# A change to a kernel

A Trainium2 kernel in raw Bass. Each change is traced through the code before it is run; then its result is given, and at the end why.

## The inputs

From the reference program:

~~~python
D_MODEL = 2048
BATCH = 1
SEQ = 256
DEPTH = 1
HEAD_DIM = 128
N_HEADS_DSA = 8
N_HEADS_MOBA = 8
KV_LATENT = 256
IDX_HEADS = 16
IDX_DIM = 64
DSA_TOPK_MAX = 256
MOBA_BLOCK = 256
MOBA_TOPK_MAX = 3
N_MEM = 256
N_HEADS_MEM = 4
D_FF = -(-8 * D_MODEL // (3 * 256)) * 256
ATTN_Q_BLOCK = 128
MOBA_Q_BLOCK = 64
DSA_WIDTH = N_HEADS_DSA * HEAD_DIM
MOBA_WIDTH = N_HEADS_MOBA * HEAD_DIM
MEM_WIDTH = N_HEADS_MEM * HEAD_DIM
SPLIT_SIZES = (DSA_WIDTH, KV_LATENT, IDX_HEADS * IDX_DIM, IDX_DIM, IDX_HEADS,
               MOBA_WIDTH, MOBA_WIDTH, MOBA_WIDTH, D_MODEL, D_MODEL)
IN_WIDTH = sum(SPLIT_SIZES)
ALPHA = (2.0 * DEPTH) ** 0.25
BETA = (8.0 * DEPTH) ** -0.25
LN_EPS = 1e-5
D_MIX = D_MODEL
D_FOURIER = D_MIX // 2
N_FOURIER_GROUPS = 4
FOURIER_GROUP = D_FOURIER // N_FOURIER_GROUPS
D_MLSTM = D_MIX - D_FOURIER
N_MLSTM_HEADS = 4
HEAD_V = D_MLSTM // N_MLSTM_HEADS
HEAD_QK = HEAD_V // 2
D_QK = N_MLSTM_HEADS * HEAD_QK
N_GATES = 4 * N_MLSTM_HEADS
CHUNK = 64
def setup_inputs(seed=0):
    out = dict(first_inputs(seed))
    for name, value in second_inputs(seed + 1).items():
        if name != "x":
            out[name + "_2"] = value
    return out
def setup_inputs(seed=0):
    import zlib
    import numpy as np
    out = dict(_drawn_inputs(seed))
    spreads = {}
    factors = {'b_gate': 8.0,
     'kv_norm_g': 8.0,
     'idx_k_norm_g': 8.0,
     'idx_k_norm_b': 8.0,
     'norm1_w_2': 8.0,
     'mlstm_norm_w_2': 28.144,
     'norm2_w_2': 8.0,
     'b_conv_2': 8.0,
     'norm_f_w_2': 7.681}
    for name, (base, spread) in spreads.items():
        noise = np.random.default_rng([zlib.crc32(name.encode()), seed]).standard_normal(out[name].shape)
        drawn = base * np.exp(spread * noise) if base else spread * noise
        out[name] = __import__('jax').numpy.asarray(drawn.astype(out[name].dtype))
    for name, factor in factors.items():
        out[name] = (out[name] * factor).astype(out[name].dtype)
    return out
~~~

## The kernel

This version passes the check below. Parts that the changes do not touch are left out, as marked.

~~~python
from contextlib import ExitStack
import numpy as np
import concourse.bass as bass
from concourse import mybir
F32 = mybir.dt.float32
F32R = mybir.dt.float32r
BF16 = mybir.dt.bfloat16
I32 = mybir.dt.int32
ALU = mybir.AluOpType
ACT = mybir.ActivationFunctionType
AX_X = mybir.AxisListType.X
P = 128
S = 256
T = S // P
D = 2048
KT = D // P
# ... lines 17 to 19 left out
LATENT = 256
IDX_HEADS = 16
IDX_DIM = 64
# ... lines 23 to 28 left out
ADA = 6 * D // P
# ... lines 30 to 45 left out
TILES = [("latent", 3), ("q_idx", 8), ("v_moba", 8), ("w_uk", 1), ("w_uv", 1),
         ("qk", 24), ("gate_a", 16), ("gates", 32), ("out1", 16), ("k_mem", 4), ("q_mem", 4), ("v_mem", 4), ("o_mem", 4), ("up1", 8 * FC), ("down1", FT),
         ("lstm_gates", 1), ("lstm_q", 4), ("lstm_k", 4), ("lstm_v", 8), ("lstm_o", 8), ("fourier", 8), ("out2", 16),
         ("up2", 8 * FC), ("down2", FT)]
CHUNKS = [("latent", 1), ("q_idx", 2), ("v_moba", 2), ("w_uk", 2), ("w_uv", 2),
          ("qk", 6), ("gate_a", 4), ("gates", 12), ("k_mem", 1), ("q_mem", 1), ("v_mem", 1), ("up1", 2 * FC), ("lstm_gates", 1), ("lstm_q", 1), ("lstm_k", 1),
          ("lstm_v", 2), ("lstm_o", 2), ("fourier", 2), ("up2", 2 * FC)]
WIDE = [("out1", 16), ("o_mem", 4), ("down1", FT), ("out2", 16), ("down2", FT)]
COLS = [("b_gate", 2 * KT), ("b_ada", ADA), ("norm1", KT), ("norm2", KT), ("norm_m", 8), ("w_conv", 3 * 2 * FT),
        ("b_conv", 2 * FT), ("slope", HEADS)]
def starts(parts):
    found, n = {}, 0
    for name, size in parts:
        found[name] = n
        n += size
    return found, n
AT, G = starts(TILES)
CH, _ = starts(CHUNKS)
SRC, _ = starts(WIDE)
COL, NCOL = starts(COLS)
# ... lines 66 to 71 stand in the diff
        self.eng, self.sem, self.n, self.i, self.per = eng, sem, 0, None, 0
    def mark(self, ins):
        ins.then_inc(self.sem, 1)
        self.n += 1
    def wait(self):
        self.eng.wait_ge(self.sem, at(self.n, self.i, self.per))
    def enter(self, i, per):
        self.i, self.per, self.n0 = i, per, self.n
    def leave(self, turns):
        assert self.n - self.n0 == self.per, (self.n - self.n0, self.per)
        self.i, self.n = None, self.n0 + turns * self.per
def at(first, i=None, per=0):
    return first if i is None else i * per + first
def two_blocks(nc, x, xt, memt, stream, w_ada, cols, rows, ln_g, ln_b, norm_f, c_row, gate_bias, dft, out, max_store, gate_store):
    with ExitStack() as ctx:
        def sem(name):
            return ctx.enter_context(nc.semaphore(name))
        place = [16512]
        def sb(name, shape, dt=F32, offset=None):
            here = place[0] if offset is None else offset
            if offset is None:
# ... lines 93 to 95 left out
        raw = [sb(f"raw{s}", [P, D]) for s in range(4)]
        whi = sb("whi", [P, 4, 1024], F32R)
        wlo = sb("wlo", [P, 4, 1024], F32R)
# ... lines 99 to 105 left out
        res = sb("res", [P, T, D])
# ... lines 107 to 113 left out
        gate_row = sb("gate_row", [P, D], F32, at_xhi + 8192)
        gamma = sb("gamma", [P, D], F32, at_xlo)
        beta = sb("beta", [P, D], F32, at_xlo + 8192)
# ... lines 117 to 119 left out
        vall = sb("vall", [P, T, D], F32, at_pool + 32768)
        xT = sb("xT", [P, KT, S], F32, at_pool + 32768)
# ... lines 122 to 125 left out
        ckv = sb("ckv", [P, T, LATENT], F32, at_pool)
        kw = sb("kw", [P, T, IDX_DIM + IDX_HEADS], F32, at_pool + 2048)
        kn = sb("kn", [P, T, 2 * IDX_DIM], F32, at_pool + 3072)
        kc = sb("kc", [P, T, IDX_DIM], F32, at_pool + 4096)
        ksq = sb("ksq", [P, T, IDX_DIM], F32, at_pool + 4608)
# ... lines 131 to 134 left out
        wi = sb("wi", [P, T, IDX_HEADS], F32, at_res + 14400)
# ... lines 136 to 148 left out
        cb = sb("cb", [P, D])
        ada = [sb(f"ada{s}", [P, D]) for s in range(2)]
        gate_a = sb("gate_a", [P, KT, S], F32, place[0] - 2 * 4 * D)
# ... lines 152 to 160 left out
        row = sb("row", [P, LATENT + 2 * IDX_DIM])
# ... lines 162 to 174 left out
        gates_in_rows = [gate_row, sb("gate_row2", [P, D], F32, at_pool2 + 20480)]
        xn = sb("xn", [P, T, D], F32, at_pool)
# ... lines 177 to 190 left out
        gbias = sb("gbias", [P, 1], F32, at_pool2 + 31936)
        lx = sb("lx", [P, 768], F32, at_pool)
        le = sb("le", [P, 768], F32, at_pool + 3072)
        lp = sb("lp", [P, 768], F32, at_pool + 6144)
        lh = sb("lh", [P, T, DV], F32, at_pool + 9216)
        fy = sb("fy", [P, 2, 2 * S], F32, at_pool)
        l_squares = sb("l_squares", [P, DV], F32, at_pool + 13312)
        g_in = sb("g_in", [LH, 2, S], F32, at_pool)
        g_fo = sb("g_fo", [LH, 2, S], F32, at_pool + 2048)
        g_e = sb("g_e", [LH, 2, S], F32, at_pool + 4096)
        g_sum = sb("g_sum", [LH, 2, S], F32, at_pool + 6144)
        g_a = sb("g_a", [LH, 2, S], F32, at_pool + 8192)
        g_max = sb("g_max", [LH, 2, S], F32, at_pool + 11264)
        g_m = sb("g_m", [LH, 2, S], F32, at_pool + 13312)
        iota_i = sb("iota_i", [P, 384], I32, at_pool)
        ps = ctx.enter_context(nc.psum_tensor("ps", [P, 8, 512], F32))
        def var(n, t=0, w=1):
            return small[:, 2 * n + t:2 * n + t + w]
        def rstd(n, t=0, w=1):
# ... lines 210 to 216 stand in the diff
        weights_used = sem("weights_used")
        pair_read = [sem(f"pair_read{p}") for p in range(2)]
        x_landed = sem("x_landed")
        xT_landed = [sem(f"xT_landed{q}") for q in range(4)]
        mem_landed = sem("mem_landed")
        mhi_ready = sem("mhi_ready")
        mlo_ready = sem("mlo_ready")
        consts_landed = sem("consts_landed")
        late_landed = sem("late_landed")
        cb_landed = sem("cb_landed")
        cb_ready = sem("cb_ready")
        ln_landed = sem("ln_landed")
        ada_landed = [sem(f"ada_landed{s}") for s in range(2)]
        ada_used = sem("ada_used")
        built = sem("built")
        xT_done = sem("xT_done")
        xhi_ready = sem("xhi_ready")
        xlo_ready = sem("xlo_ready")
        shi_ready = sem("shi_ready")
# ... lines 236 to 299 left out
        f_second = sem("f_second")
        f_read = sem("f_read")
        mix_f = sem("mix_f")
        gate_tiles_ready = sem("gate_tiles_ready")
        gate_landed = sem("gate_landed")
        l_max_landed = sem("l_max_landed")
        max_stored = sem("max_stored")
        gate_stored = sem("gate_stored")
        out_ready = sem("out_ready")
        out_landed = sem("out_landed")
        act_order = sem("act_order")
        dve_order = sem("dve_order")
        def through(g, half=2):
            return 2 * g + half
        def pair(c):
            return ps[:, 2 * (c % 2):2 * (c % 2) + 2, :].rearrange("p b n -> p (b n)")
        def reads(c):
            return c // 2 + 1
        def bank_of(h):
            return (2 * (CH["fourier"] + h // 2) + h % 2) % 4
# ... lines 320 to 330 stand in the diff
                    sp.dma_start(raw[s][:], stream[at(s + 4, i, 4)]).then_inc(raw_landed[s], 16)
            for g in range(G // 4 * 4, G):
                sp.wait_ge(lo_ready, 2 * (g - 4) + 2)
                sp.dma_start(raw[g % 4][:], stream[g]).then_inc(raw_landed[g % 4], 16)
            for n in range(2 * T):
                t, cut = n // 2, slice(D // 2 * (n % 2), D // 2 * (n % 2) + D // 2)
                sp.wait_ge(out_ready, n + 1)
                sp.dma_start(out[t * P:(t + 1) * P, cut], xn[:, t, cut]).then_inc(out_landed, 16)
            sp.wait_ge(out_landed, 16 * 2 * T)
        @block.gpsimd
        def _(pool):
            pool.memset(ident[:], 0.0).then_inc(built, 1)
            pool.memset(ones[:], 1.0).then_inc(built, 1)
            pool.memset(zeros[:], 0.0).then_inc(built, 1)
            pool.memset(expo[:], -0.5).then_inc(built, 1)
            pool.memset(causal[:], 0.0).then_inc(built, 1)
            pool.wait_ge(built, 5)
            pool.affine_select(out=ident[:], in_=ident[:], compare_op=ALU.not_equal, fill=1.0, base=0,
                               pattern=[[-1, P]], channel_multiplier=1).then_inc(built, 1)
            for q0, c0, c1 in ((0, 0, 128), (128, 128, 384)):
# ... lines 351 to 363 left out
            def ada_turns(n0, turns, per):
                with pool.Fori(0, turns) as i:
                    for s in range(per):
                        pool.wait_ge(ada_used, at(n0 + s - 1, i, per))
                        pool.wait_ge(built, 11)
                        pool.dma_start(ada[s % 2][:], w_ada[at(n0 + s, i, per)]).then_inc(ada_landed[s % 2], 16)
# ... lines 370 to 393 left out
            pool.wait_ge(max_stored, 16)
            pool.dma_start(l_max[:].rearrange("p h n -> p (h n)"),
                           max_store.rearrange("h n -> (h n)").rearrange("(o n) -> o n", o=1).partition_broadcast(P))\
                .then_inc(l_max_landed, 16)
            for n in range(10, 14):
                power(n, 2)
            pool.wait_ge(gate_tiles_ready, 1)
            for n in range(2):
                pool.dma_start(gate_store[n:n + 1].rearrange("o (k q) -> (o k) q", q=P), gate_tiles[:, n]).then_inc(gate_stored, 16)
            pool.wait_ge(gate_stored, 32)
            pool.wait_ge(weights_used, through(AT["out2"] - 1))
            gate_rows(0)
            power(14, 1)
            power(15, 1)
            pool.wait_ge(f_second, LH)
            pool.wait_ge(l_p, LH)
            gate_rows(1)
            power(16, 1)
            power(17, 1)
# ... lines 413 to 430 stand in the diff
                        act.wait_ge(weights_used, at(h - 3, i, 2 * per))
# ... lines 432 to 438 stand in the diff
                for b in range(b0, b1):
                    act.wait_ge(xT_done, 8 * (n - 2) + b + 1)
                    act.activation(blocks_of(xhi, n, b), ps[:, bank + b].rearrange("p (k t) -> p k t", k=2), ACT.Copy)\
                       .then_inc(xhi_ready, 1)
            def x_upper_modulated(n, shift):
                act.wait_ge(mod_ready, n - 3)
                for b in range(8):
                    if b % 2 == 0:
                        act.wait_ge(xT_done, 8 * (n - 2) + b + 1)
                        if b >= 2:
                            act.wait_ge(xlo_ready, 8 * (n - 1) + b - 1)
                        for f in range(2):
                            k = 2 * b + f
                            order.mark(act.activation(modulated[:, 0, S * f:S * f + S], ps[:, b, S * f:S * f + S], ACT.Identity,
                                                      bias=mod[:, shift + k:shift + k + 1], scale=scale_col[:, k:k + 1]))
                        order.wait()
                    else:
                        act.wait_ge(odd_modulated, 4 * (n - 4) + b // 2 + 1)
                    act.activation(blocks_of(xhi, n, b), modulated[:, b % 2].rearrange("p (k t) -> p k t", k=2), ACT.Copy)\
                       .then_inc(xhi_ready, 1)
            def read_out(c, g, dst, func=ACT.Copy, half=2, i=None, per=0):
                act.wait_ge(weights_used, at(through(g, half), i, 2 * per))
                if i is not None:
                    params_in_place()
                act.activation(dst, pair(c), func).then_inc(pair_read[c % 2], 1)
            def read_out_rows(c, g, dst, func=ACT.Copy, half=2):
                act.wait_ge(weights_used, through(g, half))
                act.activation(dst, ps[:, 2 * (c % 2):2 * (c % 2) + 2, :], func).then_inc(pair_read[c % 2], 1)
# ... lines 467 to 479 stand in the diff
            act.wait_ge(pair_read[CH["latent"] % 2], reads(CH["latent"]))
            for t in range(T):
                act.activation(idx_r[:, t, 0:LATENT], ckv[:, t], ACT.Square, accum_out=misc(t)).then_inc(ck_squared, 1)
            upper(g0 + 4)
            upper(g0 + 5)
            act.dma_start(cb[:], c_row.partition_broadcast(P)).then_inc(cb_landed, 16)
            act.wait_ge(small_T, 1)
            act.activation(ckhi[:].rearrange("p c t -> p (c t)"), ps[:, 4], ACT.Copy).then_inc(ckhi_ready, 1)
            act.wait_ge(small_T, 2)
            act.activation(kiT[:], ps[:, 5, 0:S], ACT.Copy).then_inc(ki_ready, 1)
            for g in range(AT["q_idx"] + 2, AT["q_idx"] + 8):
                upper(g + 1)
                if g in (AT["q_idx"] + 3, AT["q_idx"] + 7):
                    c = CH["q_idx"] + (g > AT["q_idx"] + 3)
                    read_out(c, g, tiles4(qi, 4 * (c - CH["q_idx"])))
                if g == AT["q_idx"] + 5:
                    act.wait_ge(cb_landed, 16)
                    act.activation(cb[:], cb[:], ACT.Silu).then_inc(cb_ready, 1)
            for n in range(8):
                g = AT["v_moba"] + n
                upper(g + 1)
                for h in (2 * n, 2 * n + 1):
# ... lines 502 to 504 left out
                    act.activation(idx_r[:, h % 2], ps[:, 4 + h % 4], ACT.Relu, scale=IDX_DIM ** -0.5).then_inc(idx_relu, 1)
# ... lines 506 to 517 left out
            with act.Fori(0, 3) as i:
                for s in range(8):
                    upper(g0 + s + 1, i, 8)
                    if s % 4 == 3:
                        read_out(CH["qk"] + s // 4, g0 + s, qk[:, bass.ds(at(s - 3, i, 8), 4)].rearrange("p k t -> p (k t)"),
                                 i=i, per=8)
            g0, c0 = AT["gate_a"], CH["gate_a"]
            with act.Fori(0, 2) as i:
                for q in range(4):
                    g = g0 + 2 * q
                    for j in range(2):
                        act.activation(qs[:, j], qk[:, at(8 * j + q, i, 4)], ACT.Copy).then_inc(qv_ready, 1)
                        act.activation(vs[:, j], vall[:, :, bass.ds(at(1024 * j + HD * q, i, 4 * HD), HD)], ACT.Copy)\
                           .then_inc(qv_ready, 1)
                    upper(g + 1, i, 8)
                    for j in range(2):
                        for t, (k0, k1) in enumerate(((0, 128), (128, 384))):
                            act.wait_ge(att_max, at(4 * q + 2 * j + t + 1, i, 16))
                            act.activation(att_e[:, j, k0:k1], att_s[:, j, k0:k1], ACT.Exp, bias=misc(8 + 2 * j + t),
                                           accum_out=misc(12 + 2 * j + t)).then_inc(att_exp, 1)
                    upper(g + 2, i, 8)
                    for j in range(2):
                        act.wait_ge(att_T, at(2 * q + j + 1, i, 8))
                        act.activation(att_pT[:, j], ps[:, 6 + j, 0:384], ACT.Copy).then_inc(att_pT_ready, 1)
                    if q % 2 == 1:
                        c = c0 + q // 2
                        read_out(c, g + 1, gate_a[:, bass.ds(at(2 * q - 2, i, 8), 4)].rearrange("p k t -> p (k t)"), i=i, per=8)
# ... lines 545 to 563 left out
            def wide_start(name, n_ln=None):
                act.wait_ge(weights_used, through(AT[name] - 1))
                if n_ln is not None:
                    act.dma_start(gamma[:], ln_g[n_ln:n_ln + 1].partition_broadcast(P)).then_inc(ln_landed, 16)
                    act.dma_start(beta[:], ln_b[n_ln:n_ln + 1].partition_broadcast(P)).then_inc(ln_landed, 16)
            def first_turn(src, hi=shi):
                for s in range(4):
                    act.activation(hi[:, s], src[:, s], ACT.Copy).then_inc(shi_ready, 1)
            def later_turns(name, src, n0, turns, hi=shi):
                g0 = AT[name] + 4 * n0
                def turn(i):
                    for s in range(4):
                        act.activation(hi[:, s], src[:, at(4 * n0 + s, i, 4)], ACT.Copy).then_inc(shi_ready, 1)
# ... lines 577 to 582 left out
            def squares(src, counts, centred, rows=(0, 1), dst=None):
                for t in rows:
                    act.wait_ge(mean_ready if centred else res_ready, counts[t])
                    bias = misc(2 + t) if centred else 0.0
                    act.activation(ps[:, 4 * t:4 * t + 4].rearrange("p b n -> p (b n)") if dst is None else dst[:], src[:, t],
# ... lines 588 to 596 left out
            def mem_upper(part):
                act.wait_ge(mem_landed, 16 * part + 16)
                for q in range(2):
                    k = 8 * part + 4 * q
                    act.activation(mhi[:, k:k + 4], mem_part[:, 4 * q:4 * q + 4], ACT.Copy).then_inc(mhi_ready, 1)
# ... lines 602 to 637 left out
            for h in range(HEADS_MEM):
                act.wait_ge(m_T, h + 1)
                act.activation(mem_pT[:, h], ps[:, spare + h % 2], ACT.Copy).then_inc(m_pT, 1)
# ... lines 641 to 644 left out
            for h in range(HEADS_MEM):
                act.wait_ge(m_o, h + 1)
                act.activation(shi[:, h], ps[:, 4 + h, 0:S], ACT.Copy).then_inc(shi_ready, 1)
# ... lines 648 to 685 left out
            for n in range(8):
                upper(g0 + n + 1)
                if n % 4 == 3:
# ... lines 689 to 692 left out
                    for t in range(T):
                        ins = act.activation(lv[:, t, 2 * (n // 4):2 * (n // 4) + 2, 0:DV],
                                             ps[:, 2 * (c % 2) + t].rearrange("p (h v) -> p h v", h=2), ACT.Copy)
# ... lines 696 to 704 left out
            for n in range(4):
# ... lines 706 to 717 left out
                else:
# ... lines 719 to 721 left out
                    act.activation(uf_late[:], ps[:, 2 * (c % 2) + 1], ACT.Copy).then_inc(uf_copied, 1)
            for h in range(4):
# ... lines 724 to 726 left out
                act.activation(fa_late[:, h % 2], ps[:, bank_of(h), S:2 * S], ACT.Copy).then_inc(f_copied, 1)
                if h == 1:
                    l_squared(LH - 1)
            for h in range(4):
# ... lines 731 to 733 left out
                act.activation(fy[:, h % 2], ps[:, bank_of(h)], ACT.Copy).then_inc(f_read, 1)
                ends = ps[:, bank_of(h), 0:2 * P + 2].rearrange("p (f k) -> p f k", f=2)[:, :, P // 2:P + 1:P // 2]
                act.activation(mixT[:, 2 * h:2 * h + 2, 0:P + 1:P], ends, ACT.Copy).then_inc(f_read, 1)
# ... lines 737 to 768 left out
                        silu_of_first(i)
            for s in range(4):
                upper(AT["down2"] - 4 + s + 1)
                if s == 0:
                    middle_tap(0, FC - 1)
                if s == 2:
                    silu_of_first(FC - 1)
            act.wait_ge(conv_done, FC)
            first_turn(hid, dhi)
            middle_tap(1, FC - 1)
            g0 = AT["down2"]
            upper(g0 + 1)
            wide_start("down2")
            act.dma_start(gamma[:], norm_f.partition_broadcast(P)).then_inc(ln_landed, 16)
            for s in range(1, 4):
                upper(g0 + s + 1)
            later_turns("down2", hid, 1, FC - 2, dhi)
            act.wait_ge(conv_done, FC + 1)
            later_turns("down2", hid, FC - 1, 1, dhi)
            squares(res, (12, 13), False)
# ... lines 789 to 800 stand in the diff
                dve.wait_ge(xhi_ready, b + 1)
                dve.tensor_tensor(blocks_of(xlo, 1, b), xT[:, 2 * b:2 * b + 2], blocks_of(xhi, 1, b).bitcast(F32), ALU.subtract)\
                   .then_inc(xlo_ready, 1)
            def x_rest(n, src=None, shift=None, b0=0, b1=8, bank=0):
                for b in range(b0, b1):
                    if src is not None and b % 2 == 0:
                        odd = b + 1
                        dve.wait_ge(xT_done, 8 * (n - 2) + odd + 1)
                        if b >= 2:
                            dve.wait_ge(xlo_ready, 8 * (n - 1) + b)
                        for f in range(2):
                            k = 2 * odd + f
                            ins = dve.tensor_scalar(modulated[:, 1, S * f:S * f + S], ps[:, odd, S * f:S * f + S],
                                                    scale_col[:, k:k + 1], mod[:, shift + k:shift + k + 1], ALU.mult, ALU.add)
                        ins.then_inc(odd_modulated, 1)
                    dve.wait_ge(xhi_ready, 8 * (n - 1) + b + 1)
                    full = ps[:, bank + b] if src is None else src[:, b % 2]
                    dve.tensor_tensor(blocks_of(xlo, n, b), full.rearrange("p (k t) -> p k t", k=2),
                                      blocks_of(xhi, n, b).bitcast(F32), ALU.subtract)\
                       .then_inc(xlo_ready, 1)
            def modulation(n, i=None, per=0):
                slot = n % 2
                dve.wait_ge(ada_landed[slot], at(16 * (n // 2 + 1), i, 8 * per))
# ... lines 824 to 836 stand in the diff
            dve.wait_ge(weights_used, through(g0 + 2))
            dve.wait_ge(built, 11)
            order.mark(dve.tensor_copy(kw[:], ps[:, 0:2, LATENT:wide_n]))
            dve.tensor_copy(ckv[:], ps[:, 0:2, 0:LATENT]).then_inc(pair_read[0], 1)
            dve.wait_ge(ck_squared, 2)
            dve.tensor_scalar(var(0, 0, 2), misc(0, 2), 1.0 / LATENT, LN_EPS, ALU.mult, ALU.add).then_inc(var_ready, 1)
            order.wait()
            order.mark(dve.tensor_reduce(misc(2, 2), kw[:, :, 0:IDX_DIM], AX_X, ALU.add))
            order.wait()
            order.mark(dve.tensor_scalar(misc(4, 2), misc(2, 2), -1.0 / IDX_DIM, None, ALU.mult))
            order.wait()
            for t in range(T):
                order.mark(dve.tensor_scalar(kc[:, t], kw[:, t, 0:IDX_DIM], misc(4 + t), None, ALU.add))
            order.wait()
            order.mark(dve.tensor_tensor(ksq[:], kc[:], kc[:], ALU.mult))
            order.wait()
            order.mark(dve.tensor_reduce(misc(6, 2), ksq[:], AX_X, ALU.add))
            order.wait()
            dve.tensor_scalar(var(1, 0, 2), misc(6, 2), 1.0 / IDX_DIM, LN_EPS, ALU.mult, ALU.add).then_inc(var_ready, 1)
            order.mark(dve.tensor_scalar(wi[:], kw[:, :, IDX_DIM:IDX_DIM + IDX_HEADS], IDX_HEADS ** -0.5, None, ALU.mult))
# ... lines 857 to 859 left out
            for t in range(T):
                dve.scalar_tensor_tensor(out=ckv[:, t], in0=ckv[:, t], scalar=rstd(0, t), in1=row[:, 0:LATENT],
                                         op0=ALU.mult, op1=ALU.mult).then_inc(ck_ready, 1)
            dve.wait_ge(rstd_ready, 2)
            for t in range(T):
                order.mark(dve.scalar_tensor_tensor(out=kc[:, t], in0=kc[:, t], scalar=rstd(1, t),
                                                    in1=row[:, LATENT:LATENT + IDX_DIM], op0=ALU.mult, op1=ALU.mult))
            order.wait()
            for t in range(T):
                for n in range(2):
                    dve.tensor_tensor(kn[:, t, IDX_DIM * n:IDX_DIM * n + IDX_DIM], kc[:, t],
                                      row[:, LATENT + IDX_DIM:LATENT + 2 * IDX_DIM], ALU.add).then_inc(kn_ready, 1)
            rest(g0 + 5)
            dve.wait_ge(ckhi_ready, 1)
            dve.tensor_tensor(cklo[:].rearrange("p c t -> p (c t)"), ps[:, 4], ckhi[:].rearrange("p c t -> p (c t)").bitcast(F32),
                              ALU.subtract).then_inc(cklo_ready, 1)
# ... lines 876 to 898 left out
            dve.wait_ge(idx_added, IDX_HEADS)
# ... lines 900 to 934 left out
            with dve.Fori(0, 2) as i:
                order.enter(i, 24)
                for q in range(4):
# ... lines 938 to 943 left out
                    for j in range(2):
# ... lines 945 to 949 left out
                        for t, (k0, k1) in enumerate(((0, 128), (128, 384))):
                            dve.tensor_reduce(misc(8 + 2 * j + t), att_s[:, j, k0:k1], AX_X, ALU.max, negate=True)\
                               .then_inc(att_max, 1)
                    for j in range(2):
# ... lines 954 to 956 left out
                        for t, (k0, k1) in enumerate(((0, 128), (128, 384))):
                            dve.tensor_scalar(att_e[:, j, k0:k1], att_e[:, j, k0:k1], misc(12 + 2 * j + t), None, ALU.mult)\
# ... lines 959 to 963 left out
                    for j in range(2):
                        dve.wait_ge(att_ohi, at(2 * q + j + 1, i, 8))
                        dve.tensor_tensor(olo[:, at(8 * j + q, i, 4)], ps[:, 4 + j, 0:S],
                                          ohi[:, at(8 * j + q, i, 4)].bitcast(F32), ALU.subtract).then_inc(att_free, 1)
                order.leave(2)
            def first_turn(name, src, hi=shi, lo=slo):
                for s in range(4):
                    dve.wait_ge(shi_ready, SRC[name] + s + 1)
                    dve.tensor_tensor(lo[:, s], src[:, s], hi[:, s].bitcast(F32), ALU.subtract).then_inc(slo_ready, 1)
            def rests_of_first_turn(name, ada0=None):
                for s in range(4):
                    rest(AT[name] + s + 1)
                    if ada0 is not None and s in (1, 2):
                        modulation(ada0 + s - 1)
            def later_turns(name, src, n0, turns, ada0=None, hi=shi, lo=slo):
                g0, k0 = AT[name] + 4 * n0, SRC[name] + 4 * n0
                def turn(i):
                    for s in range(4):
                        dve.wait_ge(shi_ready, at(k0 + s + 1, i, 4))
                        dve.tensor_tensor(lo[:, s], src[:, at(4 * n0 + s, i, 4)], hi[:, s].bitcast(F32), ALU.subtract)\
                           .then_inc(slo_ready, 1)
                        rest(g0 + s + 1, i, 4)
                        if ada0 is not None and s in (1, 2):
# ... lines 987 to 1009 left out
            def add_rows(n, g):
                for t in range(T):
# ... lines 1012 to 1019 left out
                    dve.tensor_scalar(misc(2 + t), misc(t), -1.0 / D, None, ALU.mult).then_inc(mean_ready, 1)
            def norm_rows(n, job, beside=None):
                dve.wait_ge(ln_landed, 32 * (n + 1))
                for t in range(T):
                    dve.wait_ge(sq_ready, 2 * n + t + 1)
                    dve.tensor_scalar(var(job + t), misc(4 + t), 1.0 / D, LN_EPS, ALU.mult, ALU.add).then_inc(var_ready, 1)
                    order.mark(dve.scalar_tensor_tensor(out=res[:, t], in0=res[:, t], scalar=misc(2 + t), in1=gamma[:],
                                                        op0=ALU.add, op1=ALU.mult))
                    if beside is not None:
# ... lines 1029 to 1031 left out
                    for d0, d1 in ((0, D),) if t == 0 else ((0, D // 2), (D // 2, D)):
                        dve.scalar_tensor_tensor(out=res[:, t, d0:d1], in0=res[:, t, d0:d1], scalar=rstd(job + t),
                                                 in1=beta[:, d0:d1], op0=ALU.mult, op1=ALU.add).then_inc(res_ready, 1)
            def rms_rows(squared, job, last=False):
                for t in range(T):
                    dve.wait_ge(sq_ready, squared + t + 1)
                    dve.tensor_scalar(var(job + t), misc(4 + t), 1.0 / D, RMS_EPS, ALU.mult, ALU.add).then_inc(var_ready, 1)
                    dve.wait_ge(rstd_ready, job + t + 1)
                    if last:
                        for d0 in (0, D // 2):
                            cut = slice(d0, d0 + D // 2)
# ... lines 1043 to 1059 left out
            def mem_rest(part):
                for q in range(2):
                    k = 8 * part + 4 * q
                    dve.wait_ge(mhi_ready, 2 * part + q + 1)
                    dve.tensor_tensor(mlo[:, k:k + 4], mem_part[:, 4 * q:4 * q + 4], mhi[:, k:k + 4].bitcast(F32), ALU.subtract)\
# ... lines 1065 to 1100 left out
            for h in range(HEADS_MEM):
                dve.wait_ge(shi_ready, SRC["o_mem"] + h + 1)
                dve.tensor_tensor(slo[:, h], ps[:, 4 + h, 0:S], shi[:, h].bitcast(F32), ALU.subtract).then_inc(slo_ready, 1)
# ... lines 1104 to 1108 left out
            def up_tiles(it, i=None):
                g, c = g0 + 8 * it, c0 + 2 * it
                for s in range(8):
                    rest(g + s + 1, i, 8)
                    if s == 7:
                        if i is None:
# ... lines 1115 to 1156 left out
            order.mark(dve.scalar_tensor_tensor(out=g_fo[:], in0=g_fo[:], scalar=0.0, in1=g_e[:], op0=ALU.min, op1=ALU.subtract))
# ... lines 1158 to 1162 left out
            order.mark(dve.tensor_tensor(g_a[:], g_in[:], g_sum[:], ALU.subtract))
# ... lines 1164 to 1172 left out
            def exponents(h):
                dve.wait_ge(l_max_landed, 16)
                for d, st, t0, t1, c0 in BLOCKS:
                    n = 8 * d + 4 * st + h
                    ins = dve.tensor_scalar(lx[:, c0:c0 + t1 - t0], l_max[:, h, S * d + t0:S * d + t1], lcols[:, 0, n:n + 1], 0.0,
                                            ALU.subtract, ALU.max)
# ... lines 1179 to 1220 left out
            def halves_of_tokens(n):
# ... lines 1222 to 1225 left out
                dve.tensor_tensor(uf[:, 1, 512 * n:512 * n + 512], early, uf_late[:], ALU.subtract)                   .then_inc(pair_read[c % 2], 1)
            def halves_of_width(h):
# ... lines 1228 to 1230 left out
                dve.tensor_tensor(fa[h][:, 1], early, fa_late[:, h % 2], ALU.subtract).then_inc(f_halved, 1)
            def mirrored(h):
# ... lines 1233 to 1236 left out
                for first, cos0, sin0, count in ((1, 0, half - 1, half), (2, half + 1, 0, half - 1)):
                    cos, sin = cosines[:, :, cos0:cos0 + count], sines[:, :, sin0:sin0 + count]
                    dve.tensor_tensor(mixT[:, 2 * h:2 * h + 2, first:P:2], cos, sin, ALU.subtract)
# ... lines 1240 to 1333 left out
        def _(pe):
            def transpose_rows(n, src, ready=None, counts=None):
                for t in range(T):
                    for b in range(8):
                        if counts is not None and b == 0:
                            pe.wait_ge(ready[t] if len(counts) == T else ready, counts[t])
                        if counts is not None and len(counts) > T and (t, b) == (1, 4):
                            pe.wait_ge(ready, counts[2])
                        for f in range(2):
                            k = 2 * b + f
                            ins = pe.transpose(ps[:, b, S * f + P * t:S * f + P * t + P], src[:, t, P * k:P * k + P], ident[:])
                        if t == T - 1:
                            ins.then_inc(xT_done, 1)
            def tokens(n):
                return (lambda kt: block_of(xhi, n, kt)), (lambda kt: block_of(xlo, n, kt))
            def blocks_in(hi, lo):
                return (lambda kt: hi[:, kt]), (lambda kt: lo[:, kt])
            def bank_pair(c, i=None, per=0):
                if c >= 2:
                    pe.wait_ge(pair_read[c % 2], at(c // 2, i, per))
# ... lines 1354 to 1365 stand in the diff
                            if form == "T":
                                o = ps[:, 2 * (c % 2) + m // 2, S * (m % 2):S * (m % 2) + S]
                                ins = pe.matmul(o, w[:, k, P * m:P * m + P], a(kt), start=begins and n == 0 and m % 2 == 0,
                                                stop=ends and n == 2, skip_group_check=True)
                            else:
                                o = ps[:, 2 * (c % 2) + m, 0:width]
                                ins = pe.matmul(o, a(kt)[:, P * m:P * m + P], w[:, k, :], start=begins and n == 0,
                                                stop=ends and n == 2, skip_group_check=True)
                ins.then_inc(weights_used, 1)
            def chunk(g0, c, form, left, tiles=4, k0=0, i=None, per=0, chunks=0, fresh=None, beside=None):
                bank_pair(c, i, chunks)
                for s in range(tiles):
                    for half in range(2):
                        product(g0 + s, half, c, form, left, k0 + 4 * s + 2 * half, 2, 512, s == 0 and half == 0,
                                s == tiles - 1 and half == 1, i, per, fresh)
                        if beside is not None:
                            beside(2 * s + half)
            def wide_tile(g, k, s, i=None, left=(shi, slo), first=False, reads_of=(), sources_in_banks=False):
                hi, lo = left
                steps = [(half, t) for half in range(2) for t in range(T)]
# ... lines 1386 to 1390 left out
                for n_step, (half, t) in enumerate(steps):
                    h = 2 * g + half
                    if t == 0 or first:
                        pe.wait_ge(lo_ready, at(h + 1, i, 8))
# ... lines 1395 to 1400 left out
                    for a, w in ((hi, whi), (hi, wlo), (lo, whi)):
                        for n in range(2):
                            ins = pe.matmul(ps[:, 4 * t + 2 * half + n], a[:, s, P * t:P * t + P],
                                            w[:, h % 4, 512 * n:512 * n + 512], start=first and a is hi and w is whi, stop=False,
# ... lines 1405 to 1407 left out
                    elif s == 3 and n_step == 2:
                        ins.then_inc(weights_used, 1)
                    elif s == 3 and n_step == 1:
                        ins.then_inc(first_rows_done, 1)
            def wide(name, turns, left=(shi, slo), reads_of=(), sources_in_banks=False):
                g0, k0 = AT[name], SRC[name]
                for s in range(4):
                    wide_tile(g0 + s, k0 + s, s, None, left, s == 0, reads_of, sources_in_banks)
                if turns > 1:
                    with pe.Fori(0, turns - 1) as i:
                        for s in range(4):
                            wide_tile(g0 + 4 + s, k0 + 4 + s, s, i, left)
            g, c = AT["latent"], CH["latent"]
            for n in range(6):
                product(g + n // 2, n % 2, c, "N", tokens(1), 3 * n, min(3, KT - 3 * n), LATENT + IDX_DIM + IDX_HEADS, n == 0,
                        n == 5, fresh=1)
# ... lines 1424 to 1443 left out
            for s in range(8):
# ... lines 1445 to 1449 left out
                for t in range(T):
                    for h in (2 * s, 2 * s + 1):
                        r0 = IDX_DIM * (h % 2)
                        ins = pe.matmul(ps[:, 4 + h % 4, S * t:S * t + S], qi[r0:r0 + IDX_DIM, s, P * t:P * t + P],
                                        kiT[r0:r0 + IDX_DIM, :], start=True, stop=True, skip_group_check=True)
# ... lines 1455 to 1463 left out
            with pe.Fori(0, 3) as i:
                for q in range(2):
                    chunk(AT["qk"] + 4 * q, CH["qk"] + q, "T", tokens(1), i=i, per=8, chunks=1)
            pe.wait_ge(idx_relu, IDX_HEADS)
            g0, c0 = AT["gate_a"], CH["gate_a"]
            with pe.Fori(0, 2) as i:
                for q in range(4):
# ... lines 1471 to 1473 left out
                    for n in range(4):
                        product(g0 + 2 * q + n // 2, n % 2, c, "T", tokens(1), 8 * (q % 2) + 2 * n, 2, 512, q % 2 == 0 and n == 0,
                                q % 2 == 1 and n == 3, i, 8)
                        if n == 0:
                            pe.wait_ge(qv_ready, at(4 * q + 4, i, 16))
                            pe.wait_ge(att_free, at(2 * q + 1, i, 8))
                            for j, k0 in enumerate((24, 16)):
                                key = qk[:, at(k0 + q, i, 4)]
# ... lines 1482 to 1501 left out
            with pe.Fori(0, 2) as i:
                for unit in range(2):
                    g, c = g0 + 8 * unit, c0 + 3 * unit
                    chunk(g, c, "T", blocks_in(ohi, olo), 2, 0, i, 16, 3)
                    chunk(g + 2, c + 1, "T", tokens(1), i=i, per=16, chunks=3)
                    chunk(g + 6, c + 2, "T", blocks_in(ohi, olo), 2, 8, i, 16, 3)
            wide("out1", 4, reads_of=(c0 + 10, c0 + 11))
            def queries_beside(half):
                if half in (6, 7):
                    pe.wait_ge(res_ready, 3)
                    for b in range(4 * half - 24, 4 * half - 20):
                        if b >= 4:
                            pe.wait_ge(xlo_ready, 8 + b - 3)
# ... lines 1515 to 1541 left out
            chunk(AT["q_mem"], CH["q_mem"], "T", tokens(2), fresh=2)
# ... lines 1543 to 1554 left out
            with pe.Fori(0, FC) as i:
                for q in range(2):
                    chunk(AT["up1"] + 4 * q, CH["up1"] + q, "T", tokens(3), i=i, per=8, chunks=1, fresh=3 if q == 0 else None)
# ... lines 1558 to 1561 left out
            for half in range(2):
                product(g, half, c, "T", tokens(4), 8 * half, 8, P, half == 0, half == 1, fresh=4)
# ... lines 1564 to 1628 left out
            def f_width(h):
                pe.wait_ge(f_halved, h + 1)
                for part, k0, width in ((0, 0, P + 1), (1, P + 1, P - 1)):
                    for fo in range(2):
                        o = 2 * (P + 1) * part + width * fo
                        ins = pe.matmul(ps[:, bank_of(h), o:o + width], dftc[:, 2 * P * part + P * fo:2 * P * part + P * fo + P],
                                        fa[h][:, fo, k0:k0 + width], start=part + fo == 0, stop=part + fo == 2,
# ... lines 1636 to 1652 left out
            for q in range(2):
                chunk(AT["up2"] + 4 * q, CH["up2"] + q, "T", tokens(5), fresh=5 if q == 0 else None)
            with pe.Fori(0, FC - 1) as i:
                for q in range(2):
                    chunk(AT["up2"] + 8 + 4 * q, CH["up2"] + 2 + q, "T", tokens(5), i=i, per=8, chunks=1)
            wide("down2", FC, (dhi, dlo[1]), (CH["up2"] + 2 * FC - 2, CH["up2"] + 2 * FC - 1))
def tiles_by_chunk(w):
    k, n = w.shape
    return w.reshape(k // 512, 4, P, n // 512, 512).transpose(3, 0, 2, 1, 4).reshape(n // 512, k // 512, P, D)
def tiles_of_latent(w):
    return w.reshape(2, P, 2, 512).transpose(1, 2, 0, 3).reshape(1, P, D)
def tile_of_gates(w):
    out = np.zeros((P, KT, 4, 32), w.dtype)
    out[..., 0:LH] = w.reshape(KT, P, 4, LH).transpose(1, 0, 2, 3)
    return out.reshape(1, P, D)
def weight_stream(a):
    flat = lambda w: w.reshape(-1, P, D)
# ... lines 1670 to 1673 left out
    for name, width in (("q_dsa", 1024), ("c_kv", 256), ("q_idx", 1024), ("k_idx", 80), ("q_m", 1024), ("k_m", 1024),
                        ("v_m", 1024), ("ga", D), ("gb", D)):
# ... lines 1676 to 1683 left out
    few = LATENT + IDX_DIM + IDX_HEADS
# ... lines 1685 to 1690 left out
    even_and_odd = w_out2[:1024].reshape(4, P, 2, D).transpose(0, 2, 1, 3).reshape(1024, D)
    w_out2 = np.concatenate([even_and_odd, w_out2[1024:]], axis=0)
    parts = [
        flat(latent), flat(tiles_by_chunk(o["q_idx"])), flat(tiles_by_chunk(o["v_m"])),
        tiles_of_latent(a["w_uk"][0].transpose(2, 0, 1).reshape(LATENT, 1024)),
        tiles_of_latent(a["w_uv"][0].transpose(1, 0, 2).reshape(LATENT, 1024)),
# ... lines 1697 to 1702 left out
def kernel(**inputs):
# ... lines 1704 to 1720 left out
    arrays = {
        "x": a["x"][0],
        "xt": blocks_of_tokens(a["x"][0]),
        "memt": blocks_of_tokens(a["mem"][0]),
        "stream": weight_stream(a),
        "w_ada": np.ascontiguousarray(a["w_ada_2"].T).reshape(ADA, P, D),
# ... lines 1727 to 1733 left out
        "norm_f": a["norm_f_w_2"].reshape(1, D),
# ... lines 1735 to 1739 left out
    assert arrays["stream"].shape[0] == G, (arrays["stream"].shape, G)
    nc = bacc.Bacc("TRN2", target_bir_lowering=False, num_devices=1)
    args = [nc.dram_tensor(f"in_{k}", v.shape, F32, kind="ExternalInput").ap() for k, v in arrays.items()]
    out = nc.dram_tensor("out_0", (S, D), F32, kind="ExternalOutput").ap()
    max_store = nc.dram_tensor("max_store", (LH, 2 * S), F32, kind="Internal").ap()
    gate_store = nc.dram_tensor("gate_store", (2, D), F32, kind="Internal").ap()
    two_blocks(nc, *args, out, max_store, gate_store)
    r = run_bass_kernel_spmd(nc, [{f"in_{k}": v for k, v in arrays.items()}], core_ids=[0])
    return r.results[0]["out_0"].reshape(1, S, D)
~~~

## The check

Each version is built for the chip and then run in the instruction-level simulator with its race detector on. The run must end, and the outputs must be finite and agree with the reference within bounds. A version can fail by a data race, a semaphore race, a deadlock, NaN or inf, wrong values, a read of memory that it has not written, or a refusal by the build. The simulator fills memory that was never written with NaN and refuses most reads of bytes that still belong to an earlier tile.

## Change 1, to the kernel above

~~~diff
--- before.py
+++ after.py
@@ -66,6 +66,7 @@
 TURNS_DONE = [(SRC[name] + size) // 4 for name, size in WIDE]
 ADA_OUT, ADA_UP, ADA_DOWN = 2, 6, 2
 assert 4 * ADA_OUT + FC * ADA_UP + (FT // 4) * ADA_DOWN == ADA
+FEW = LATENT + IDX_DIM + IDX_HEADS
 BLOCKS = [(0, 0, 0, 256, 0), (0, 1, 128, 256, 256), (1, 0, 0, 128, 384), (1, 1, 0, 256, 512)]
 class Order:
     def __init__(self, eng, sem):
@@ -210,7 +211,11 @@
             return small[:, 40 + 2 * n + t:40 + 2 * n + t + w]
         def misc(n, w=1):
             return small[:, 80 + n:80 + n + w]
+        first_part_landed = sem("first_part_landed")
         first_half_landed = sem("first_half_landed")
+        first_part_hi = sem("first_part_hi")
+        first_part_ready = sem("first_part_ready")
+        xT_first_landed = sem("xT_first_landed")
         raw_landed = [sem(f"raw_landed{s}") for s in range(4)]
         hi_ready = sem("hi_ready")
         lo_ready = sem("lo_ready")
@@ -320,11 +325,14 @@
         block = ctx.enter_context(nc.Block())
         @block.sync
         def _(sp):
-            sp.dma_start(xT[:, 0:4], xt[:, 0:4]).then_inc(xT_landed[0], 16)
+            sp.dma_start(xT[:, 0:2], xt[:, 0:2]).then_inc(xT_first_landed, 16)
+            sp.dma_start(xT[:, 2:4], xt[:, 2:4]).then_inc(xT_landed[0], 16)
+            sp.dma_start(xT[:, 4:8], xt[:, 4:8]).then_inc(xT_landed[1], 16)
             sp.dma_start(raw[0][:, D // 2:D], stream[0, :, D // 2:D]).then_inc(raw_landed[0], 16)
-            for s in range(1, 4):
+            for s in range(2, 4):
                 sp.dma_start(xT[:, 4 * s:4 * s + 4], xt[:, 4 * s:4 * s + 4]).then_inc(xT_landed[s], 16)
-                sp.dma_start(raw[s][:], stream[s]).then_inc(raw_landed[s], 16)
+                sp.dma_start(raw[s - 1][:], stream[s - 1]).then_inc(raw_landed[s - 1], 16)
+            sp.dma_start(raw[3][:], stream[3]).then_inc(raw_landed[3], 16)
             with sp.Fori(0, G // 4 - 1) as i:
                 for s in range(4):
                     sp.wait_ge(lo_ready, at(2 * s + 2, i, 8))
@@ -413,18 +421,21 @@
         @block.scalar
         def _(act):
             order = Order(act, act_order)
-            act.dma_start(raw[0][:, 0:D // 2], stream[0, :, 0:D // 2]).then_inc(first_half_landed, 16)
+            act.dma_start(raw[0][:, 0:FEW], stream[0, :, 0:FEW]).then_inc(first_part_landed, 16)
+            act.dma_start(raw[0][:, FEW:D // 2], stream[0, :, FEW:D // 2]).then_inc(first_half_landed, 16)
             act.dma_start(col[:], cols).then_inc(consts_landed, 16)
             act.dma_start(row[:], rows.partition_broadcast(P)).then_inc(consts_landed, 16)
             def params_in_place():
                 act.wait_ge(consts_landed, 32)
-            def upper(g, i=None, per=0):
+            def upper(g, i=None, per=0, halves=(0, 1)):
                 if g >= G:
                     return
-                for half in range(2):
+                for half in halves:
                     h = 2 * g + half
                     if g == 0 and half == 0:
                         act.wait_ge(first_half_landed, 16)
+                        act.activation(whi[:, 0, FEW:1024], raw[0][:, FEW:1024], ACT.Copy).then_inc(hi_ready, 1)
+                        continue
                     elif g == 0 or half == 0:
                         act.wait_ge(raw_landed[g % 4], at(16 * (g // 4 + 1), i, 4 * per))
                     if h >= 4:
@@ -432,7 +443,9 @@
                     act.activation(whi[:, h % 4], raw[g % 4][:, 1024 * half:1024 * half + 1024], ACT.Copy)\
                        .then_inc(hi_ready, 1)
             def x_first_upper(b):
-                if b % 2 == 0:
+                if b == 0:
+                    act.wait_ge(xT_first_landed, 16)
+                elif b == 1 or b % 2 == 0:
                     act.wait_ge(xT_landed[b // 2], 16)
                 act.activation(blocks_of(xhi, 1, b), xT[:, 2 * b:2 * b + 2], ACT.Copy).then_inc(xhi_ready, 1)
             def x_upper(n, b0=0, b1=8, bank=0):
@@ -467,13 +480,17 @@
             def tiles4(tensor, k0):
                 return tensor[:, k0:k0 + 4].rearrange("p k t -> p (k t)")
             g0 = AT["latent"]
-            for b in range(2):
-                x_first_upper(b)
-            upper(g0)
-            for b in range(2, 4):
-                x_first_upper(b)
+            x_first_upper(0)
+            act.wait_ge(first_part_landed, 16)
+            act.activation(whi[:, 0, 0:FEW], raw[0][:, 0:FEW], ACT.Copy).then_inc(first_part_hi, 1)
+            upper(g0, halves=(0,))
+            x_first_upper(1)
+            x_first_upper(2)
+            upper(g0, halves=(1,))
+            x_first_upper(3)
+            x_first_upper(4)
             upper(g0 + 1)
-            for b in range(4, 8):
+            for b in range(5, 8):
                 x_first_upper(b)
             upper(g0 + 2)
             upper(g0 + 3)
@@ -789,12 +806,16 @@
         @block.vector
         def _(dve):
             order = Order(dve, dve_order)
-            def rest(g, i=None, per=0):
+            def rest(g, i=None, per=0, halves=(0, 1)):
                 if g >= G:
                     return
-                for half in range(2):
+                for half in halves:
                     h = 2 * g + half
                     dve.wait_ge(hi_ready, at(h + 1, i, 2 * per))
+                    if h == 0:
+                        dve.tensor_tensor(wlo[:, 0, FEW:1024], raw[0][:, FEW:1024], whi[:, 0, FEW:1024].bitcast(F32),
+                                          ALU.subtract).then_inc(lo_ready, 1)
+                        continue
                     dve.tensor_tensor(wlo[:, h % 4], raw[g % 4][:, 1024 * half:1024 * half + 1024], whi[:, h % 4].bitcast(F32),
                                       ALU.subtract).then_inc(lo_ready, 1)
             def x_first_rest(b):
@@ -824,13 +845,18 @@
                 dve.scalar_tensor_tensor(out=ada[slot][:], in0=ada[slot][:], scalar=1.0, in1=cb[:], op0=ALU.mult, op1=ALU.mult,
                                          accum_out=mod[:, bass.ds(at(n, i, per), 1)]).then_inc(ada_used, 1)
             g0, wide_n = AT["latent"], LATENT + IDX_DIM + IDX_HEADS
-            for b in range(2):
-                x_first_rest(b)
-            rest(g0)
-            for b in range(2, 4):
-                x_first_rest(b)
+            x_first_rest(0)
+            dve.wait_ge(first_part_hi, 1)
+            dve.tensor_tensor(wlo[:, 0, 0:FEW], raw[0][:, 0:FEW], whi[:, 0, 0:FEW].bitcast(F32), ALU.subtract)\
+               .then_inc(first_part_ready, 1)
+            rest(g0, halves=(0,))
+            x_first_rest(1)
+            x_first_rest(2)
+            rest(g0, halves=(1,))
+            x_first_rest(3)
+            x_first_rest(4)
             rest(g0 + 1)
-            for b in range(4, 8):
+            for b in range(5, 8):
                 x_first_rest(b)
             rest(g0 + 2)
             rest(g0 + 3)
@@ -1354,12 +1380,19 @@
             def product(g, half, c, form, left, k0, ks, width, first, last, i=None, per=0, fresh=None):
                 h = 2 * g + half
                 if fresh is not None:
-                    pe.wait_ge(xlo_ready, 8 * (fresh - 1) + max(2 + 2 * (c % 2), (k0 + ks + 1) // 2))
-                pe.wait_ge(lo_ready, at(h + 1, i, 2 * per))
+                    pe.wait_ge(xlo_ready, 8 * (fresh - 1) + (1 if h == 0 else (k0 + ks + 1) // 2))
+                if h > 0 or i is not None:
+                    pe.wait_ge(lo_ready, at(h + 1, i, 2 * per))
                 hi, lo = (w[:, h % 4, 0:ks * width].rearrange("p (k n) -> p k n", k=ks) for w in (whi, wlo))
                 lhi, llo = left
                 for k in range(ks):
                     kt = k0 + k
+                    if h == 0 and i is None:
+                        if k == 0:
+                            pe.wait_ge(first_part_ready, 1)
+                        else:
+                            pe.wait_ge(lo_ready, 1)
+                            pe.wait_ge(xlo_ready, k // 2 + 1)
                     begins, ends = first and k == 0, last and k == ks - 1
                     for m in range(width // P if form == "T" else T):
                         for n, (w, a) in enumerate(((hi, lhi), (hi, llo), (lo, lhi))):
~~~

### Trace

1. Hunks in order.
- Module: `FEW = 256 + 64 + 16 = 336`.
- Semaphores: four new ones, `first_part_landed`, `first_part_hi`, `first_part_ready`, `xT_first_landed`.
- SP: the xT load of blocks 0:4 becomes 0:2 and 2:4, and the raw loads move later.
- ACT loads: half 0 of `raw[0]` is split at column 336. `upper` gains `halves` and a branch for h = 0.
- `x_first_upper`: new waits for b = 0 and b = 1.
- ACT start order, DVE `rest` and DVE start order: same split and interleave.
- PE `product`: the `fresh` wait loses `max(2 + 2 * (c % 2), ...)`, the `lo_ready` wait is skipped at h = 0, and per-k waits are added there.

2. Do the start loads cover every byte read? Columns 0:336 come under `first_part_landed`, 336:1024 under `first_half_landed`, and 1024:2048 under `raw_landed[0]`. xT 0:2 comes under `xT_first_landed`, 2:4 under `xT_landed[0]`, 4:8 under `xT_landed[1]`, and 8:12 and 12:16 in the loop with s = 2, 3. The raw loads are `raw[1]`, `raw[2]`, then `raw[3]` after the loop. All four slots are loaded once, with 16 each.

3. Does each ACT read wait for its load? Block b = 0 (kt 0, 1) waits for `xT_first_landed`. b = 1 waits for `xT_landed[0]`. b = 2 waits for `xT_landed[1]`, and b = 3 reads kt 6, 7 of that same load. b = 4 waits for `xT_landed[2]` and b = 6 for `xT_landed[3]`. `upper(g0, halves=(0,))` reads columns 336:1024 only, after `first_half_landed`; an earlier wait covers 0:336. Every part has its wait.

4. Can the start lock up?
- ACT runs x0, first part, h0, x1, x2, h1, x3, x4, tile 1.
- DVE runs the same order, each step waiting only on the matching ACT step.
- PE at n = 0 (g = 0, half 0, k0 = 0, ks = 3): the fresh wait is `xlo_ready` 1.
- At k = 0 it waits for `first_part_ready` 1. At k = 1 it waits for `lo_ready` 1 and `xlo_ready` 1. At k = 2 it waits for `xlo_ready` 2.
- n = 1 has k0 = 3, so `xlo_ready` (3+3+1)//2 = 3 and `lo_ready` 2; kt 5 lies in block 2, which 3 covers. n = 5 (k0 = 15, ks = 1) gives 8.
- DVE reaches each value without needing PE, since h < 4 takes no `weights_used` wait. No cycle.

5. Is the k = 0 slice of `whi` and `wlo` complete? `hi` is viewed as k × 336, so k = 0 is columns 0:336, exactly the first part. k = 1 and 2 are 336:1008, inside 336:1024. `wlo` 0:336 is guarded by `first_part_ready`, and `whi` 0:336 by `first_part_hi` through DVE. The new operands are SBUF slices with the dtypes of the old ones.

6. Is `raw[0]` reloaded too early? SP waits for `lo_ready` 2. DVE's read of 0:336 precedes its two incrementing reads on DVE, whose queue the Trainium skill calls strict FIFO, and ACT's read of 0:336 is ordered by `first_part_hi`. No overtaking is apparent.

7. What did the removed `max(2 + 2 * (c % 2), ...)` do? For n ≥ 2 the input comes by `transpose_rows`, which writes `ps[:, b, ...]` for b = 0 to 7. For n = 2 and 3, `x_upper` and `x_rest` then read `ps[:, bank + b]`. The "T" product writes `ps[:, 2 * (c % 2) + m // 2, ...]`, which is banks 0 and 1 for even c and 2 and 3 for odd c. So the removed term, 2 or 4, counted blocks whose banks the product overwrites. The new count covers only operands. The question is whether each caller still has its banks drained.

8. fresh = 1, latent: xT comes from DRAM, so banks 0 and 1 hold no transposes. Nothing is lost there.

9. fresh = 2, q_mem. CH sums to 1+2+2+2+2+6+4+12+1 = 32, so c = 32 and banks 0, 1. The `queries_beside` lines make b ≥ 4 wait for `xlo_ready` 8 + b - 3, meaning block b - 4 has been read, so these transposes seem to reuse four banks. The deciding lines and the `bank` argument are left out. No verdict on this place.

10. fresh = 4, lstm gates. FT = 5632/128 = 44, and up1 advances AT by 8 per FC and has 2·FC chunks. Following v_mem = 33, up1 starts at 34, so lstm_gates is at 34 + 2·FC, which is even. Width is P, so m = 0 only, in bank 0. ks = 8 gives count (8+1)//2 = 4, so bank 0 is drained. The second half waits for all 8 before later chunks on the same queue. Covered.

11. fresh = 3, up1, c = 34, even, `i` = 0, s = 0, half 0. k0 = 0, ks = 2, so the wait is `xlo_ready` 16 + (0+2+1)//2 = 17, formerly 18. At 17 only block 0 has been subtracted. Then k = 0, m = 2 writes `ps[:, 1, 0:256]` with `start` true. Bank 1 still holds transposed block 1. If x_upper(3) takes bank = 0, as `transpose_rows` lays it out, ACT reads it for `xhi_ready` 18 and DVE reads `full = ps[:, bank + b]` after that, before `xlo_ready` 18.

12. Does another wait order PE behind those reads? `bank_pair(34)` waits for `pair_read[0]` ≥ 17, an older chunk's reads. `lo_ready` at h + 1 concerns the first up1 tile; the visible loop runs `rest(g + s + 1)`, one tile ahead, so that tile is prepared before the loop. Whether it comes before or after x_rest(3) is not printed, so fresh = 3 is not closed by itself.

13. fresh = 5, up2, settles the matter further. From lstm_gates even, the chunks are 1+1+1+2+2+2 = 9, so CH["up2"] is odd and the banks are 2 and 3. The wait is 8·4 + 1 = 33, formerly 36. In `x_upper_modulated(5)`, b = 2 makes ACT wait for `xlo_ready` 8·4 + 1 = 33 before it reads `ps[:, 2, ...]`. DVE at b = 2 waits for `xlo_ready` 34 before it reads `ps[:, 3, ...]`. So PE is released by the same count that first allows ACT's read of bank 2, and before the count that allows DVE's read of bank 3.

14. Is PE held elsewhere at up2? `bank_pair` again waits only for an older chunk's `pair_read[1]`. `lo_ready` belongs to the weight tile; if it came only after all of x_rest(5) it would hide the fault, but the pattern prepares tiles one ahead, and the old term would have been needless. From the printed waits, PE writes bank 2 with nothing ordering it against ACT. The Trainium skill (PSUM) says TensorE writing one bank and quadrant while ScalarE or VectorE reads it raises a collision error, with wrong data for the reader.

15. Weighing: the start-up split closes. The lost drain term leaves PE writing banks 1 (up1) and 2, 3 (up2) while ACT and DVE have yet to read the transposes. Wrong values would follow at the output, but the race detector meets the unordered accesses during the run, first at up1. The hidden weight order is the one thing that could save it. Forecast: a data race on PSUM.

Verdict before the run: it fails with a data race (chance of passing: 5 in 100).

### Result

The version failed with a data race.

~~~text
PsumBankConflict: PSUM bank conflict (core 0): PE WRITE(ps) and the earlier DVE READ(ps) both use PSUM bank 1, partitions 0-31, and nothing orders them: the earlier instruction is DVE instruction #591 and engine PE is only synchronized with DVE instructions through #590.
Prior Instruction I-3907 : DVE TensorTensor wait:S[xhi_ready]>=18 out=[dt.float32r@xlo_56_set+540:[[4124, 128], [1, 512]]] in=[dt.float32@ps_set+512:[[4096, 128], [1, 512]], dt.float32@xhi_55_set+540:[[4124, 128], [1, 512]]] op=AluOpType.subtract  update:S[xlo_ready]++1
Current Instruction I-9100 :  PE Matmult out=[dt.float32@ps_set+512:[[4096, 128], [1, 256]]] in=[dt.float32r@xhi_55_set+28:[[4124, 128], [1, 256]], dt.float32r@whi_53_set+2304:[[4096, 128], [1, 128]]] start_tensor_calc=True stop_tensor_calc=False tile_size=(128, 128) tile_position=(0, 0) 
~~~

## Trying a fix

Step 11 found it: DVE #591, waiting for `xhi_ready` 18, reads PSUM bank 1 for block 1, while PE, released at 17, writes there with m = 2. The repair restores the bank term in `product`, covering `fresh` 2 to 5, and keeps 1 at h = 0.

~~~diff
--- before.py
+++ after.py
@@ -1381,5 +1381,5 @@
                 h = 2 * g + half
                 if fresh is not None:
-                    pe.wait_ge(xlo_ready, 8 * (fresh - 1) + (1 if h == 0 else (k0 + ks + 1) // 2))
+                    pe.wait_ge(xlo_ready, 8 * (fresh - 1) + (1 if h == 0 else max(2 + 2 * (c % 2), (k0 + ks + 1) // 2)))
                 if h > 0 or i is not None:
                     pe.wait_ge(lo_ready, at(h + 1, i, 2 * per))
~~~

The counts for `fresh` 2 to 5 are again those of the passing kernel: 18 at up1 and 36 at up2. The latent products keep 1 at n = 0 and 3 at n = 1, so the split start is unchanged. The failing run reached up1 without complaint about that start. No later change to the counts is printed, so a hidden second fault is the small risk. Chance of passing: 95 in 100.

The patched version passed the check.

The run confirms that the restored bank term closes the conflict and that the split start passes together with it; the patched version was not run on a chip. The patch cures the fault. It gives up only the earlier release of the first products of q_mem, up1 and up2, and keeps the one at h = 0. One expression in `product` serves every caller, so no other place needs mending.

## Why change 1 failed

The rule comes from `product` and the PSUM page: a matmul may overwrite what ACT or DVE still has to read in a bank only after the last such read. Before the change `max(2 + 2 * (c % 2), ...)` gave that order at up1, since DVE raises `xlo_ready` there by its final read of a block. A chip is exposed too (not run): the read may be spoiled by the collision, or block 1 overwritten before it is read.

The trace in hindsight. Step 11 decided it. Step 7 is too general: it gives every n ≥ 2 the layout `ps[:, b, ...]` for b = 0 to 7, but the printed waits in `queries_beside`, where block b waits for block b - 4, suggest that the blocks of n = 2 share four banks, as step 9 notes. The result settles step 12's open doubt: weight preparation, whose place is left out, did not order PE behind DVE's block 1. Step 9 (q_mem, wait 9 instead of 10) rested on left-out lines; the run reported no conflict there although it stands earlier in the PE program, so its banks are likely others. Steps 13 and 14 named up2 as a second fault, waiting for 33 where 36 stood; PE's up2 call is printed, but the call of `x_upper_modulated` for n = 5 is not, and the failing run stopped before up2, so no run tested that shorter wait. The patched version does not have it, since the term is back.

To carry over. When a wait count with a `max` is loosened to let a first product start early, work out what each term protects for every caller: here one counted operands and the other counted PSUM banks still to be drained before the matmul overwrites them.
